# A change to a kernel

A Trainium2 kernel in Tile. Each change is traced through the code before it is run; then its result is given, and at the end why.

## The inputs

From the reference program:

~~~python
D_MODEL = 1024
BATCH = 1
SEQ = 2048
DEPTH = 1
HEAD_DIM = 64
N_SLOTS = 8
GROUP_PATTERNS = ((128, 1), (512, 4), (2048, 16))
N_ATTN_GROUPS = len(GROUP_PATTERNS)
ATTN_WIDTH = N_SLOTS * HEAD_DIM
QKV_WIDTH = N_ATTN_GROUPS * ATTN_WIDTH
BLOCK = 128
SSM_WIDTH = 512
SSM_GROUP = 16
SSM_GROUPS = SSM_WIDTH // SSM_GROUP
SSM_STATE = 64
DT_MIN = 1e-3
DT_MAX = 1e-1
N_BRANCHES = 2
D_IN = 3 * QKV_WIDTH + ATTN_WIDTH + 2 * SSM_WIDTH + N_BRANCHES * D_MODEL
DEEPNORM_ALPHA = (2.0 * DEPTH) ** 0.25
DEEPNORM_BETA = (8.0 * DEPTH) ** -0.25
LN_EPS = 1e-5
kernel_name = "hybrid_dilated_attn_s5_gated_deepnorm"
_drawn_inputs = setup_inputs
def setup_inputs(seed: int = 0) -> dict:
    key = jax.random.key(seed)
    ks = jax.random.split(key, 20)
    f32 = jnp.float32
    def nrm(k, shape, scale):
        return jax.random.normal(k, shape, f32) * scale
    x = jax.random.normal(ks[0], (BATCH, SEQ, D_MODEL), f32)
    w_in = nrm(ks[1], (DEPTH, D_MODEL, D_IN), D_MODEL ** -0.5)
    w_in = w_in.at[:, :, 2 * QKV_WIDTH:3 * QKV_WIDTH].multiply(DEEPNORM_BETA)
    lam_re = -0.5 + nrm(ks[2], (DEPTH, SSM_GROUPS, SSM_STATE), 0.01)
    lam_im = (math.pi * jnp.arange(SSM_STATE, dtype=f32))[None, None, :] + nrm(ks[3], (DEPTH, SSM_GROUPS, SSM_STATE), 0.01)
    log_dt = jax.random.uniform(ks[4], (DEPTH, SSM_GROUPS), f32, math.log(DT_MIN), math.log(DT_MAX))
    b_re = nrm(ks[5], (DEPTH, SSM_GROUPS, SSM_STATE, SSM_GROUP), (2.0 * SSM_GROUP) ** -0.5)
    b_im = nrm(ks[6], (DEPTH, SSM_GROUPS, SSM_STATE, SSM_GROUP), (2.0 * SSM_GROUP) ** -0.5)
    c_re = nrm(ks[7], (DEPTH, SSM_GROUPS, SSM_GROUP, SSM_STATE), (2.0 * SSM_STATE) ** -0.5)
    c_im = nrm(ks[8], (DEPTH, SSM_GROUPS, SSM_GROUP, SSM_STATE), (2.0 * SSM_STATE) ** -0.5)
    d_skip = nrm(ks[9], (DEPTH, SSM_WIDTH), 1.0)
    w_glu = nrm(ks[10], (DEPTH, SSM_WIDTH, SSM_WIDTH), SSM_WIDTH ** -0.5)
    b_glu = nrm(ks[11], (DEPTH, SSM_WIDTH), 0.01)
    w_attn_up = nrm(ks[12], (DEPTH, ATTN_WIDTH, D_MODEL), ATTN_WIDTH ** -0.5)
    w_ssm_up = nrm(ks[13], (DEPTH, SSM_WIDTH, D_MODEL), SSM_WIDTH ** -0.5)
    w_o = nrm(ks[14], (DEPTH, D_MODEL, D_MODEL), DEEPNORM_BETA * D_MODEL ** -0.5)
    ln_g = 1.0 + nrm(ks[15], (DEPTH, D_MODEL), 0.01)
    ln_b = nrm(ks[16], (DEPTH, D_MODEL), 0.01)
    return {"x": x, "w_in": w_in, "lam_re": lam_re, "lam_im": lam_im, "log_dt": log_dt,
            "b_re": b_re, "b_im": b_im, "c_re": c_re, "c_im": c_im, "d_skip": d_skip,
            "w_glu": w_glu, "b_glu": b_glu, "w_attn_up": w_attn_up, "w_ssm_up": w_ssm_up,
            "w_o": w_o, "ln_g": ln_g, "ln_b": ln_b}
def setup_inputs(seed=0):
    import zlib
    import numpy as np
    out = dict(_drawn_inputs(seed))
    spreads = {}
    factors = {'lam_re': 64.0,
     'lam_im': 64.0,
     'log_dt': 64.0,
     'b_re': 64.0,
     'b_im': 64.0,
     'c_re': 64.0,
     'c_im': 64.0,
     'w_glu': 3.421,
     'b_glu': 200.0,
     'ln_g': 187.772,
     'ln_b': 187.404}
    for name, (base, spread) in spreads.items():
        noise = np.random.default_rng([zlib.crc32(name.encode()), seed]).standard_normal(out[name].shape)
        drawn = base * np.exp(spread * noise) if base else spread * noise
        out[name] = __import__('jax').numpy.asarray(drawn.astype(out[name].dtype))
    for name, factor in factors.items():
        out[name] = (out[name] * factor).astype(out[name].dtype)
    return out
~~~

## The kernel

This version passes the check below. Parts that the changes do not touch are left out, as marked.

~~~python
import math
from contextlib import ExitStack
import numpy as np
import concourse.bass as bass
import concourse.tile as tile
from concourse import mybir
from concourse._compat import with_exitstack
F32 = mybir.dt.float32
F32R = mybir.dt.float32r
I32 = mybir.dt.int32
AF = mybir.ActivationFunctionType
OP = mybir.AluOpType
PSUM = bass.MemoryType.PSUM
DRAM = bass.MemoryType.DRAM
LK = 768
SEQ, DM = 2048, 1024
HALF = 1024
NPAIR = 4
# ... lines 19 to 24 left out
def f32_parts(value, bits, count):
    parts, rest = [], value
    for _ in range(count - 1):
        m, e = math.frexp(rest)
        p = math.ldexp(round(math.ldexp(m, bits)), e - bits)
        parts.append(p)
        rest -= p
    parts.append(rest)
    return parts
@with_exitstack
def layer_kernel(ctx, tc, xT, xnat, w_in, w_v, w_up, w_glu, w_o, bglu, lng, lnb,
                 lam_re, lam_im, log_dt, bc_ri, dskip, ident_c, tabs_c, out):
    nc = tc.nc
    V, A, P, T, S = nc.vector, nc.scalar, nc.gpsimd, nc.tensor, nc.sync
    consts = ctx.enter_context(tc.tile_pool(name="consts", bufs=1))
    xpool = ctx.enter_context(tc.tile_pool(name="xpool", bufs=1))
    dram = ctx.enter_context(tc.tile_pool(name="dram", bufs=1, space=DRAM))
    psum = ctx.enter_context(tc.tile_pool(name="psum", bufs=1, space=PSUM))
    wp = ctx.enter_context(tc.tile_pool(name="wp", bufs=1))
# ... lines 44 to 50 left out
        S.dma_start(bgl, bglu)
    def ps_tile(tag, bufs=1):
        return psum.tile([128, 512], F32, name=tag, tag=tag, bufs=bufs)
    uD = dram.tile([512, 16, 128], F32, name="uD")
    yD = dram.tile([512, 16, 128], F32, name="yD")
    attnD = [[dram.tile([128, HALF], F32, name=f"attnD{h}{p}") for p in range(NPAIR)] for h in range(2)]
    zsD = [[dram.tile([128, HALF], F32, name=f"zsD{h}{p}") for p in range(4)] for h in range(2)]
# ... lines 58 to 63 stand in the diff
    carD = [[dram.tile([ncar[g], 128, 4, 128], F32, name=f"carD{p}{g}") for g in range(3)]
            for p in range(NPAIR)]
    X = {}
    def x_tiles(kt):
        X["h", kt] = xpool.tile([128, HALF], F32R, name=f"xh{kt}", tag=f"x{kt}")
        X["l", kt] = xpool.tile([128, HALF], F32R, name=f"xl{kt}", tag=f"x{8 + kt}")
        return X["h", kt], X["l", kt]
    def split_x(kt, raw, parts=1):
        hi, lo = x_tiles(kt)
        for k in range(parts):
            c = slice(k * HALF // parts, (k + 1) * HALF // parts)
            A.copy(hi[:, c], raw[:, c])
            V.tensor_tensor(lo[:, c], raw[:, c], hi[:, c].bitcast(F32), op=OP.subtract)
    def first_x(pool):
        raws = {}
        def load(kt):
            raws[kt] = pool.tile([128, HALF], F32, name="og", bufs=5)
            for c in range(0, HALF, 512 if kt == 0 else HALF):
                n = 512 if kt == 0 else HALF
                S.dma_start(raws[kt][:, c:c + n], xT[0, kt][:, c:c + n])
# ... lines 84 to 87 left out
        for kt in range(8):
            split_x(kt, raws[kt], 1 if kt else 2)
# ... lines 90 to 94 left out
    def next_x(h, last, raws):
        for kt, w in enumerate(last):
            yield 0.15 * w
            if kt:
                split_x(kt - 1, raws[kt - 1])
        split_x(7, raws[7])
    class Weights:
        def __init__(self, plan):
            self.plan, self.raws, self.splits, self.i = plan, [], [], 0
            self.open = False
        def fetch(self, upto):
            while len(self.raws) < min(upto, len(self.plan)):
                src = self.plan[len(self.raws)]
                n = src.shape[1]
                raw = wp.tile([128, HALF], F32, name="wraw", tag="wraw", bufs=2)
                self.raws.append((raw, n))
                if len(self.raws) > 2:
                    A.dma_start(raw[:, :n], src)
        def load_first(self, i, k):
            c = self.cols(i, k)
            S.dma_start(self.raws[i][0][:, c], self.plan[i][:, c])
        def cols(self, i, k):
            n = self.raws[i][1]
            cut = n // 2 if i > 1 else 256
            return slice(cut, n) if k else slice(0, cut)
        def split(self, upto):
            upto = min(upto, len(self.plan))
            self.fetch(upto)
            while len(self.splits) < upto:
                self.begin()
                self.finish()
        def begin(self):
            raw, n = self.raws[len(self.splits)]
            left = len(self.plan) - len(self.splits)
            if left <= 4:
                hi, lo = (mpbox["mp"].tile([128, HALF], F32R, name=f"w{n_}", tag=f"m{2 * left - 1 - k_}")
                          for k_, n_ in enumerate(("hi", "lo")))
            else:
                hi = wp.tile([128, HALF], F32R, name="whi", tag="whi", bufs=2)
                lo = wp.tile([128, HALF], F32R, name="wlo", tag="wlo", bufs=2)
            self.splits.append((hi, lo))
            self.part(0)
        def part(self, k, i=None):
            i = len(self.splits) - 1 if i is None else i
            hi, lo = self.splits[i]
            raw = self.raws[i][0]
            c = self.cols(i, k)
            A.copy(hi[:, c], raw[:, c])
            (V if i < 2 and not k else P).tensor_tensor(lo[:, c], raw[:, c], hi[:, c].bitcast(F32), op=OP.subtract)
            self.open = k == 0
        def finish(self):
            if self.open:
                self.part(1)
# ... lines 148 to 159 left out
    def gemm(wts, nkt, mh, ml, evac, outer=False, w=None, k0=0, banks=None):
        hi, lo = w or wts.take()
        last = 3 * nkt - 1
        lead = k0 == 0
        def mms(ps, t, kt):
            cols = slice(t * 512, (t + 1) * 512)
            wc = slice((k0 + kt) * 128, (k0 + kt + 1) * 128)
            for n, (w, m) in enumerate(((hi, mh), (hi, ml), (lo, mh))):
                T.matmul(ps, w[:, wc], m(kt)[:, cols], start=kt == 0 and n == 0, stop=3 * kt + n == last)
        if outer:
# ... lines 170 to 194 left out
    def xgemm(wts, evac, outer=False):
        banks = (("oa", 1), ("ob", 1)) if outer == "last" else None
        return gemm(wts, 8, lambda k: X["h", k], lambda k: X["l", k], evac, outer, banks=banks)
    def interleave(bulk, bulk_total, side, side_total):
        b = s = 0.0
        bulk_on = side_on = True
        while bulk_on or side_on:
            if side_on and (not bulk_on or s / side_total <= b / bulk_total):
                try:
                    s += next(side)
                except StopIteration:
                    side_on = False
            else:
                try:
                    b += next(bulk)
                except StopIteration:
                    bulk_on = False
    def iter_until(gen, total):
        s = 0.0
        while s < total:
# ... lines 215 to 220 stand in the diff
        next(load)
        wts.load_first(1, 0)
        next(load)
        wts.load_first(0, 1)
        wts.load_first(1, 1)
        wts.begin()
        next(load)
        wts.begin()
        wts.i = 2
        w = wts.splits[:2]
        ps = [[ps_tile(*b) for b in (("proj", 2), ("proj", 2))], [ps_tile(*b) for b in (("oa", 1), ("ob", 1))]]
        def mms(blk, kt):
            wc = slice(kt * 128, (kt + 1) * 128)
            for t in range(2):
                cols = slice(t * 512, (t + 1) * 512)
                for n, (a, m) in enumerate(((0, "h"), (0, "l"), (1, "h"))):
                    T.matmul(ps[blk][t], w[blk][a][:, wc], X[m, kt][:, cols],
                             start=kt == 0 and n == 0, stop=kt == 7 and n == 2)
        order = [(k, b) for k in range(6) for b in range(2)] + [(6, 0), (7, 0), (6, 1), (7, 1)]
        for kt, blk in order:
            if blk == 0 and kt < 7:
                next(load)
            if (kt, blk) == (0, 0):
                for i in range(2):
                    wts.part(1, i)
# ... lines 246 to 256 left out
    def spread(bulk, load, every):
        for n, w in enumerate(bulk):
            if n % every == 0:
                load(n // every)
            yield w
    def chain(gens):
        for g in gens:
# ... lines 264 to 318 stand in the diff
            A.copy(vs, ps)
            A.dma_start(vd[256 * b:256 * b + 256].rearrange("(i k) c -> k i c", i=2), vs)
# ... lines 321 to 326 stand in the diff
                S.dma_start(j.KC[s][:, :n].bitcast(F32),
                            carD[pair][g].rearrange("n k f c -> k n f c")[:, :n, s])
        load_v()
        for k, w in enumerate(xgemm(wts, ev_k)):
            yield w
            if k == 4:
                split_v()
        jobs.append(j)
    def v_gemm(evac):
        w = [wts.take(), None]
        wts.ahead()
        for grp in range(2):
            ps = [ps_tile("proj", 2).rearrange("t (i c) -> t i c", i=2) for _ in range(2)]
            for half_k in range(2):
                if grp == 0 and half_k == 1:
                    w[1] = wts.take()
                for t in range(4):
                    o = ps[t // 2][:, t % 2]
                    for k4 in range(4):
                        kt = 4 * half_k + k4
                        wc = slice(k4 * 256, (k4 + 1) * 256)
                        for n, (m, wx) in enumerate((("h", 0), ("h", 1), ("l", 0))):
                            i = 4 * grp + t
                            T.matmul(o, X[m, kt][:, 128 * i:128 * i + 128], w[half_k][wx][:, wc],
# ... lines 351 to 355 left out
                            if grp == 0:
                                wts.finish()
                        if t == 1:
                            wts.ahead2()
                    if half_k and t % 2:
                        evac(2 * grp + t // 2, ps[t // 2])
# ... lines 362 to 368 stand in the diff
        cst = ap.tile([128, 6, 16], F32, name="cst")
        S.dma_start(cst, bass.AP(tensor=statD[h][pair].tensor, offset=statD[h][pair].offset,
                                 ap=[[16, 128], [2 * HALF, 6], [1, 16]]))
        yield
        nm = cst.rearrange("q (g s) c -> q g s c", g=3)
        M = ap.tile([128, 16], F32, name="cM")
        e = ap.tile([128, 3, 16], F32, name="ce")
        d = ap.tile([128, 3, 16], F32, name="cd")
        V.tensor_tensor(M, nm[:, 0, 0], nm[:, 1, 0], op=OP.min)
        V.tensor_tensor(M, M, nm[:, 2, 0], op=OP.min)
        V.tensor_tensor(e, M[:, None, :].to_broadcast([128, 3, 16]), nm[:, :, 0, :], op=OP.subtract)
        A.activation(e, e, AF.Exp)
        V.tensor_tensor(d, e, nm[:, :, 1, :], op=OP.mult)
# ... lines 382 to 385 left out
        yield
        S.dma_start(bass.AP(tensor=coefD[h][pair].tensor, offset=coefD[h][pair].offset,
                            ap=[[16, 128], [2 * HALF, 3], [1, 16]]), e)
        yield
        yield
        o = [og[pair, g] for g in range(3)]
# ... lines 392 to 398 stand in the diff
                S.dma_start(cB[g][64 * s:64 * s + 64],
                            bass.AP(tensor=coefD[h][pair].tensor,
                                    offset=coefD[h][pair].offset + (2 * g + s) * HALF,
                                    ap=[[0, 64], [1, HALF]]))
        last = h == 1 and pair == NPAIR - 1
        load_coef(0)
        yield
        if last:
            yield
            load_coef(1)
            load_coef(2)
        for g in range(3):
            yield
            P.tensor_tensor(gview(o[g], g), gview(o[g], g), pview(cB[g], g), op=OP.mult)
# ... lines 413 to 424 stand in the diff
        yield
    fins = []
    self_done = object()
    def step_fin():
        for f in list(fins):
            if next(f, self_done) is self_done:
                fins.remove(f)
    def job_attn(ap, j):
        h, pair, g = j.h, j.pair, j.g
        r = DIL[g]
        bias = ap.tile([128, 2, 256], F32, name="bias")
        for s in range(2):
            slope = 2.0 ** (-(2 * pair + s + 1))
            V.tensor_scalar(bias[:, s], tabs[:, 1 if g == 2 else 0], -8.0 * slope * r, None, op0=OP.mult)
        VA, VB = j.VA, j.VB
        def save_car():
            keep = {0: slice(7, 8), 1: slice(1, 8, 2), 2: slice(0, 8)}[g]
            cd = carD[pair][g].rearrange("t k f c -> k t f c")
            S.dma_start(cd[:, :, 0], j.KA.bitcast(F32).rearrange("k (t c) -> k t c", c=128)[:, keep])
            S.dma_start(cd[:, :, 1], j.KB.bitcast(F32).rearrange("k (t c) -> k t c", c=128)[:, keep])
            S.dma_start(cd[:, :, 2], VA[:, keep].bitcast(F32))
            S.dma_start(cd[:, :, 3], VB[:, keep].bitcast(F32))
# ... lines 447 to 459 left out
        def load_k(i):
            if prev[i] == "car" and car_idx[i] + 2 < ncar[g]:
                n = car_idx[i] + 2
                for s in range(2):
                    S.dma_start(j.KC[s][:, n % 2].bitcast(F32), carD[pair][g][n][:, s])
        def load_v(i):
            if 0 <= i < 8 and prev[i] == "car":
                car[i] = ap.tile([128, 2, 128], F32R, name="carv", bufs=2)
                S.dma_start(car[i].bitcast(F32), carD[pair][g][car_idx[i]][:, 2:4])
# ... lines 469 to 471 left out
        KK = (j.KA, j.KB)
        QQ = (j.QA, j.QB)
        VV = (VA, VB)
        og[pair, g] = ap.tile([128, HALF], F32, name="og", bufs=5)
        def scol(i):
            return (i if g != 1 else (i % 2) * 4 + i // 2)
        def scores(i):
            ps2 = [ps_tile("sca"), ps_tile("scb")]
            qc = slice(i * 128, (i + 1) * 128)
            lo = 0 if prev[i] else 128
            ks = []
            for s in range(2):
                if prev[i] == "tile":
                    ks.append(KK[s][:, (i - 1) * 128:(i + 1) * 128])
                elif prev[i] == "car":
                    ks.append(j.KC[s][:, car_idx[i] % 2:i + 3:i + 2 - car_idx[i] % 2])
                else:
                    ks.append(KK[s][:, qc])
# ... lines 490 to 497 stand in the diff
            for s in range(2):
                V.tensor_tensor_reduce(sx[:, s, lo:], ps2[s][:, lo:256], bias[:, s, lo:],
                                       scale=-0.125, scalar=3.0e38, op0=OP.add, op1=OP.min,
                                       accum_out=st[:, 0, s, c:c + 1])
            for s in range(2):
                A.activation(sx[:, s, lo:], sx[:, s, lo:], AF.Exp, scale=-1.0, bias=st[:, 0, s, c:c + 1],
                             accum_out=st[:, 1, s, c:c + 1])
        def transposes(i):
            p3 = ps_tile("tr", 2).rearrange("k (s b c) -> k s b c", s=2, b=2)
            lo = 0 if prev[i] else 1
            for s in range(2):
                for b in range(lo, 2):
                    T.transpose(p3[:, s, b], Sx[i][:, s, b * 128:(b + 1) * 128], ident)
            pos = slice(2 * (i % 2) + lo, 2 * (i % 2) + 2)
            A.copy(PT[:, 0, :, pos], p3[:, :, lo:])
            V.tensor_tensor(PT[:, 1, :, pos], p3[:, :, lo:], PT[:, 0, :, pos].bitcast(F32), op=OP.subtract)
        def pv(i):
            O = ps_tile(("oa", "ob")[i % 2]).rearrange("v (s x n) -> v s x n", s=2, x=2)
            first = True
            for s in range(2):
                for b in range(0 if prev[i] else 1, 2):
                    w = VV[s][:, i] if b else car[i][:, s] if prev[i] == "car" else VV[s][:, i - 1]
                    T.matmul(O[:, s], w, PT[:, :, s, 2 * (i % 2) + b], start=first, stop=False, skip_group_check=True)
                    first = False
            ot = ap.tile([128, 2, 128], F32, name="ot", bufs=2)
            half = (slice(0, 64), slice(64, 128))
            for s in range(2):
                A.copy(ot[half[s]], O[half[1 - s], s])
            for s in range(2):
                V.tensor_tensor(ot[half[s]], O[half[s], s], ot[half[s]], op=OP.add)
            P.tensor_tensor(og[pair, g][:, i * 128:(i + 1) * 128], ot[:, 0], ot[:, 1], op=OP.add)
# ... lines 529 to 543 left out
        if g == 0:
            ps = ps_tile("tr", 2)
            T.transpose(ps[0:32, 0:128], st.rearrange("q a s i -> q (a s i)"), ident)
            st = ap.tile([32, 128], F32, name="sr")
            V.tensor_copy(st, ps[0:32, 0:128])
        fins.append(save_stats(statD[h][pair][g], st, g))
        if g == 2:
            fins.append(fin(ap, h, pair))
        yield 0.2
    def save_stats(dst, st, g):
        yield
        if g == 0:
            S.dma_start(dst.rearrange("a s (i q) -> (a s i) q", q=128), st)
            return
        s4 = st.rearrange("q a s i -> q (a s) i")
        if g == 2:
            S.dma_start(dst.rearrange("a s (q b) -> q (a s) b", b=8), s4)
            return
        for f in range(2):
            S.dma_start(dst.rearrange("a s (f q b) -> q (a s) f b", f=2, b=4)[:, :, f], s4[:, :, 4 * f:4 * f + 4])
    def u_evac(h, b):
        def ev(t, ps):
            ut = wp.tile([128, 512], F32, name="th", tag="th", bufs=2)
            u3 = ut.rearrange("c (p n) -> c p n", p=16)
            A.copy(u3, ps.rearrange("c (n p) -> c p n", p=16))
            n0 = 64 * h + 32 * t
            A.dma_start(uD[b * 128:(b + 1) * 128, :, n0:n0 + 32], u3)
# ... lines 571 to 588 stand in the diff
            V.scalar_tensor_tensor(zt[t], zt[t], 1.0, ps, op0=OP.add, op1=OP.mult)
            if t:
                store(0)
        yield from xgemm(wts, ev, outer)
        store(1)
    def gate_block(h, d, outer=False, early=False):
        box = {}
        def ev(t, ps):
            cols = slice(t * 512, (t + 1) * 512)
            if early:
                zt = wp.tile([128, 512], F32, name="th", tag="th", bufs=2)
                A.activation(zt, ps, AF.Tanh, scale=0.5)
                A.dma_start(gD[h][d][:, cols], zt)
                return
            if t == 0:
                box["g"] = gp.tile([128, HALF], F32, name="gt", tag=f"g{d % 4}")
            A.activation(box["g"][:, cols], ps, AF.Tanh, scale=0.5)
            if t == 1:
                A.dma_start(gD[h][d], box["g"])
        return xgemm(wts, ev, outer)
    plan = []
    for h in range(2):
        plan += [w_in[40 + b] for b in range(4)]
        for pair in range(NPAIR):
            for g in range(3):
                if pair % 2 == 0:
                    plan += [w_v[pair // 2, g, k] for k in range(2)]
                plan += [w_in[12 * m + g * 4 + pair] for m in range(2)]
                if pair % 2:
                    plan.append((w_in[36 + pair - 1], w_in[44 + pair // 2], w_in[36 + pair])[g])
# ... lines 619 to 624 left out
    wts = Weights(plan)
    def drain(g):
        for _ in g:
            pass
    BLK = 48 * 0.216
    G = 32
    def s5_tables(sp):
# ... lines 632 to 638 stand in the diff
            used[i] += n
            return arena[i][:, used[i] - n:used[i]]
        def cut3(k):
            return cut(G * k).rearrange("s (g k) -> s g k", g=G)
        def small():
            return cut(G)
# ... lines 645 to 649 left out
        for nm, src in (("lr", lam_re), ("li", lam_im), ("ld", log_dt)):
            prm[nm] = small()
            S.dma_start(prm[nm], src)
        Q1, Q2, P1, P2 = cut3(8), cut3(8), cut3(9), cut3(9)
        ks = cut(384).rearrange("s (g n w) -> s g n w", g=16, n=8)
# ... lines 655 to 658 left out
        def sub(o, a, b):
            V.tensor_tensor(o, a, b, op=OP.subtract)
        def ts(o, a, s1, op0, s2=None, op1=None):
            if s2 is None:
# ... lines 663 to 665 left out
        def rnd(o, a):
            ts(o, a, 12582912.0, OP.add)
            ts(o, o, 12582912.0, OP.subtract)
# ... lines 669 to 787 left out
        for par in range(2):
            rows = slice(64 * par, 64 * par + 64)
            ev = lambda ap_: ap_[rows].rearrange("s (a b) k -> s a b k", b=2)[:, :, par, 8]
            V.tensor_copy(ks[rows, :, 0, 0], ev(pr))
            V.tensor_copy(ks[rows, :, 0, 1], ev(pi))
        tk = cut(16)
        for n in range(7):
            cmul(ks[:, :, n + 1, 0], ks[:, :, n + 1, 1], ks[:, :, n, 0], ks[:, :, n, 1],
                 ks[:, :, n, 0], ks[:, :, n, 1], tk)
        ts(ks[:, :, :, 2], ks[:, :, :, 1], -1.0, OP.mult)
# ... lines 798 to 802 left out
        S.dma_start(tabD[:, o:], ks.rearrange("s g n w -> s (g n w)"))
    def s5_views(sp):
        tab = sp.tile([128, 1472], F32, name="tab")
        s5_views.tab = tab
        q = lambda a, b: tab[:, a:b].rearrange("s (g k) -> s g k", g=G)
        return (q(0, 256), q(256, 512), q(512, 800), q(800, 1088),
                tab[:, 1088:1472].rearrange("s (g n w) -> s g n w", g=16, n=8))
    with tc.tile_pool(name="ap", bufs=1) as ap:
# ... lines 811 to 817 stand in the diff
            for pair in range(NPAIR):
                for g in range(3):
                    if h or pair or g:
# ... lines 821 to 844 stand in the diff
                yield 1.0
        gates1 = [gate_block(1, d, d == 15 and "last", d < 5) for d in range(16)]
        interleave(chain([zs_block(1, b) for b in range(2, 4)] + gates1[:5]), 7 * BLK, tail(), 34.0)
    gp = ctx.enter_context(tc.tile_pool(name="gp", bufs=1))
    def s5(sp):
        prm = {"dk": sp.tile([128, G], F32, name="p_dk")}
        S.dma_start(prm["dk"], dskip)
        Q1, Q2, P1, P2, ks = s5_views(sp)
        S.dma_start(s5_views.tab, tabD)
        K0D = dram.tile([16, G, 240], F32, name="K0D")
        zt = sp.tile([16, 112], F32, name="zt0")
        V.memset(zt, 0.0)
        S.dma_start(K0D[:, :, 0:112], zt[:, None, :].to_broadcast([16, G, 112]))
        zb = {}
        for nm in ("r0", "i0", "r1", "i1"):
            zb[nm] = sp.tile([128, 192], F32, name="zb" + nm)
            V.memset(zb[nm][:, 0:64], 0.0)
        def setup(c):
            g0 = c * GC
            gs = slice(g0, g0 + GC)
            E = sp.tile([128, GC, 8, 16], F32, name="E")
            E2 = sp.tile([128, GC, 9, 16], F32, name="E2", tag="E2")
            F = sp.tile([128, GC, 9, 16], F32, name="F", bufs=3)
            bc = sp.tile([128, 4, GC, 16], F32, name="p_bc", bufs=2)
            S.dma_start(bc, bc_ri[:, :, gs])
            for k, nm in enumerate(("br", "bi", "cr", "ci")):
                prm[nm] = bc[:, k]
# ... lines 872 to 874 left out
            P.tensor_tensor(E2[:, :, 0:8], bj(Q2, 8), bq(prm["bi"], 8), op=OP.mult)
# ... lines 876 to 879 left out
            P.tensor_tensor(E2, bj(P2, 9), bq(prm["ci"], 9), op=OP.mult)
# ... lines 881 to 886 left out
            MI = sp.tile([128, GC, 128], F32, name="MI", bufs=3)
            MD = sp.tile([128, GC, 128], F32, name="MD", bufs=3)
            for q in range(GC // 4):
                ps = ps_tile("sca")
                for i in range(4):
                    gg = 4 * q + i
                    T.matmul(ps[0:16, i * 128:(i + 1) * 128], E[:, gg, 7, :],
                             F[:, gg, 0:8, :].rearrange("s k c -> s (k c)"), start=True, stop=True)
                k0 = sp.tile([16, 4, 128], F32, name="k0")
                A.copy(k0, ps[0:16].rearrange("c (g m) -> c g m", g=4))
# ... lines 897 to 899 left out
                for i in range(4):
                    gg = 4 * q + i
                    T.transpose(pt[:, i * 128:(i + 1) * 128], E[:, gg].rearrange("s j c -> s (j c)"), ident)
                A.copy(MI[:, 4 * q:4 * q + 4], pt.rearrange("c (g m) -> c g m", g=4))
# ... lines 904 to 913 left out
        def load_u(pg):
            if pg >= 16:
                return
            uT[pg] = sp.tile([128, 2, 2, 128], F32, name="uT", bufs=4)
# ... lines 918 to 921 left out
        def setup_all():
            for c in range(G // GC):
                while c >= front[0] + 3:
                    yield None
                mats[c] = yield from setup(c)
        front = [0]
        st_gen = setup_all()
        def ensure(c):
            while c < G // GC and c not in mats:
                w = next(st_gen, None)
                yield w or 0.0
        def feed():
            w = next(st_gen, None)
            return w or 0.0
        BRI, XSt = {}, {}
        def part_a(pg):
# ... lines 938 to 945 left out
            for i in range(2):
                rows = slice(64 * i, 64 * i + 64)
                src = ps[:, i * 256:(i + 1) * 256].rearrange("s (h n) -> s h n", h=2)
# ... lines 949 to 952 left out
        def part_b(pg):
# ... lines 954 to 981 left out
            for i in range(2):
                rows = slice(64 * i, 64 * i + 64)
# ... lines 984 to 988 left out
            def copies():
                for i in range(2):
                    rows = slice(64 * i, 64 * i + 64)
# ... lines 992 to 1040 left out
    def yprep(h, pool, tag, w, ring):
        c = math.sqrt(0.044715)
        def one(b):
# ... lines 1044 to 1059 left out
            hi = pool.tile([128, HALF], F32R, name=f"yh{b}", tag=f"{tag}{b}")
            lo = pool.tile([128, HALF], F32R, name=f"yl{b}", tag=f"{tag}{4 + b}")
# ... lines 1062 to 1072 left out
    def stage_glu(h, sact, stile, zs, L=V):
        late = []
        def ev_e(e, box):
            def ev(t, ps):
                if t == 0:
                    box["hi"], box["lo"] = stile(e)
                cols = slice(t * 512, (t + 1) * 512)
                th = wp.tile([128, 512], F32, name="th", tag="th", bufs=2)
                z = Y_[h, e][2][:, cols]
                A.activation(th, ps, AF.Tanh, scale=0.5, bias=bgl_h[:, e:e + 1])
                post = [late.pop()()] if late else []
                for f in post:
                    next(f)
                V.scalar_tensor_tensor(th, th, 1.0, z, op0=OP.add, op1=OP.mult)
                V.tensor_tensor(z, th, zs[e][:, cols].bitcast(F32), op=OP.mult)
                for f in post:
                    drain(f)
                def parts():
                    A.copy(box["hi"][:, cols], z)
                    yield
                    L.tensor_tensor(box["lo"][:, cols], z, box["hi"][:, cols].bitcast(F32), op=OP.subtract)
                late.append(parts)
                if t == 1:
                    sact.append((box["hi"], box["lo"]))
# ... lines 1097 to 1101 left out
        drain(late.pop()())
    def load_act(h, act, atag, raws):
        for p in range(NPAIR):
            hi, lo = atag(2 * p, "ah"), atag(2 * p + 1, "al")
# ... lines 1106 to 1109 left out
    def stage_y(h, act, sact, mact, mtag, gtag, ring):
# ... lines 1111 to 1122 left out
        for d, i in units:
# ... lines 1124 to 1127 left out
            src = (act, sact)[i]
# ... lines 1129 to 1153 left out
    V.tensor_scalar(bgl_h, bgl, 0.5, None, op0=OP.mult)
    def token_rows(ap_, h, tt):
        return ap_[1024 * h + 128 * tt:1024 * h + 128 * tt + 128]
    LN = {}
    def load_ln():
        for i, (nm, src) in enumerate((("g", lng), ("b", lnb))):
            LN[nm] = gp.tile([128, DM], F32, name="ln" + nm, tag=f"a{i}")
# ... lines 1161 to 1177 left out
        ps = {}
# ... lines 1179 to 1232 left out
        V.tensor_tensor(t, y, y, op=OP.mult)
        V.tensor_tensor(t, t, ve, op=OP.mult)
        V.tensor_scalar(t, t, -0.5, 1.5, op0=OP.mult, op1=OP.add)
        V.tensor_tensor(o, y, t, op=OP.mult)
# ... lines 1237 to 1256 left out
    def norm_tail(h, tt):
# ... lines 1258 to 1269 left out
        rows = token_rows(out, h, tt)
# ... lines 1271 to 1289 left out
    def s5_side():
        with tc.tile_pool(name="sp", bufs=1) as sp:
            yield from s5(sp)
        mpbox["mp"] = ctx.enter_context(tc.tile_pool(name="mp", bufs=1))
# ... lines 1294 to 1298 left out
    def tags(pool, base, off, dt=F32R):
        return lambda k, nm="ld": pool.tile([128, HALF], dt, name=f"{nm}{k}", tag=f"{base}{off + k}")
    def beside(bulk, side, every=1):
# ... lines 1302 to 1308 left out
    xr, zs, ar = [], {0: [], 1: []}, {0: [], 1: []}
    gates0 = [gate_block(0, d, d == 0) for d in range(16)]
    def load_x0(kt):
        xr.append(gp.tile([128, HALF], F32, name=f"xr{kt}", tag=f"a{kt}"))
# ... lines 1313 to 1333 left out
    drain(beside(stage_glu(1, sact[1], lambda e: (gp.tile([128, HALF], F32R, name=f"sh{e}", tag=f"a{2 * e}"),
# ... lines 1335 to 1339 left out
    drain(sy)
# ... lines 1341 to 1372 left out
    drain(stage_c(0, mact[0], True))
# ... lines 1374 to 1393 left out
    for nm in ("lam_re", "lam_im"):
# ... lines 1395 to 1424 left out
~~~

## The check

Each version is built for the chip and then run in the instruction-level simulator with its race detector on. The run must end, and the outputs must be finite and agree with the reference within bounds. A version can fail by a data race, a semaphore race, a deadlock, NaN or inf, wrong values, a read of memory that it has not written, or a refusal by the build. The simulator fills memory that was never written with NaN and refuses most reads of bytes that still belong to an earlier tile. Tile gives a tile its slot at its first write; tiles of one tag take their slots in the order in which the code first writes them, while other ready work may be reordered; a deadlock over slots is found when the kernel is built.

## Change 1, to the kernel above

~~~diff
--- before.py
+++ after.py
@@ -58,6 +58,7 @@
     gD = [[dram.tile([128, HALF], F32, name=f"gD{h}{d}") for d in range(16)] for h in range(2)]
     tabD = dram.tile([128, 1472], F32, name="tabD")
     vD = [[[dram.tile([HALF, 256], F32, name=f"vD{h}{p}{g}") for g in range(3)] for p in range(2)] for h in range(2)]
+    zaD = [[dram.tile([128, HALF], F32, name=f"zaD{h}{p}") for p in range(NPAIR)] for h in range(2)]
     statD = [[dram.tile([3, 2, 2, HALF], F32, name=f"statD{h}{p}") for p in range(NPAIR)] for h in range(2)]
     coefD = [[dram.tile([3, 2, HALF], F32, name=f"coefD{h}{p}") for p in range(NPAIR)] for h in range(2)]
     ncar = (1, 4, 8)
@@ -215,6 +216,31 @@
             w = next(gen)
             s += w
             yield w
+    LEAD, REST = 3.8, 2.2
+    class Side:
+        def __init__(self, gen):
+            self.gen, self.left = gen, 15.2
+        def __iter__(self):
+            return self
+        def __next__(self):
+            w = next(self.gen)
+            self.left -= w
+            return w
+        def down_to(self, left):
+            while self.left > left + 0.01:
+                w = next(self, None)
+                if w is None:
+                    return
+                yield w
+    def beneath(bulk, bulk_total, before, now):
+        b, top = 0.0, now.left
+        for w in bulk:
+            b += w
+            drain(before.down_to(REST * max(0.0, 1.0 - b / LEAD)))
+            if b > LEAD:
+                drain(before)
+                drain(now.down_to(REST + (top - REST) * max(0.0, 1.0 - (b - LEAD) / (bulk_total - LEAD))))
+        drain(now.down_to(REST))
     def first_blocks(load, evac):
         wts.fetch(2)
         wts.load_first(0, 0)
@@ -264,55 +290,66 @@
             yield from g
     def gdst(ap, g, t):
         n = (1, 4, 8)[g]
-        return ap.rearrange("c (b m) -> c m b", b=n)[:, 512 // n * t:512 // n * (t + 1)]
+        return ap.rearrange("c (b m) -> c b m", b=n)[:, :, 512 // n * t:512 // n * (t + 1)]
+    def gsrc(ap, g):
+        return ap.rearrange("c (m b) -> c b m", b=(1, 4, 8)[g])
     def pview(ap, g):
         return ap.rearrange("c (m b) -> c m b", b=(1, 4, 8)[g])
     def gview(ap, g):
         return ap.rearrange("c (b m) -> c m b", b=(1, 4, 8)[g])
     class Job:
         pass
+    qls = []
+    ql_used = [0]
+    def ql_tiles(ap):
+        if len(qls) < 2:
+            n = len(qls)
+            qls.append([ap.tile([128, HALF], F32R, name=f"QL{s}{n}") for s in "ab"])
+            for s in range(2):
+                P.memset(qls[n][s][64 - 64 * s:128 - 64 * s].bitcast(F32), 0.0)
+        ql_used[0] += 1
+        return qls[(ql_used[0] - 1) % 2]
     def job_proj(ap, wts, h, pair, g):
         j = Job()
         j.h, j.pair, j.g = h, pair, g
-        j.QA = ap.tile([128, HALF], F32R, name="QA", bufs=2)
-        j.QB = ap.tile([128, HALF], F32R, name="QB", bufs=2)
-        j.QL = ap.tile([128, HALF], F32R, name="QL", bufs=2)
-        j.KC = [ap.tile([128, 10, 128], F32R, name=nm, bufs=2) for nm in ("KA", "KB")]
-        j.KA, j.KB = (k[:, 2:].rearrange("k t c -> k (t c)") for k in j.KC)
-        j.VA = ap.tile([128, 8, 128], F32R, name="VA", bufs=2)
-        j.VB = ap.tile([128, 8, 128], F32R, name="VB", bufs=2)
-        vt = ap.tile([128, 8, 128], F32, name="VT", bufs=1)
         odd = pair % 2
         vd = vD[h][pair // 2][g]
         def load_v():
             n = (1, 4, 8)[g]
             w = 8 // n
-            src = vd[:, 128 * odd:128 * odd + 128].rearrange("(i k b) c -> b k i c", b=n, i=w)
-            for b in range(n):
-                S.dma_start(vt[:, w * b:w * b + w], src[b])
+            src = vd.rearrange("(i k b) c -> b k i c", b=n, i=w)
+            for s, dst in enumerate((j.VA, j.VB)):
+                c = 128 * odd + 64 * s
+                for b in range(n):
+                    S.dma_start(dst[:, w * b:w * b + w, 64 - 64 * s:128 - 64 * s].bitcast(F32),
+                                src[b][:, :, c:c + 64])
         def split_v():
-            A.copy(j.VA[:, :, 0:64], vt[:, :, 0:64])
-            A.copy(j.VB[:, :, 64:128], vt[:, :, 64:128])
-            P.tensor_tensor(j.VA[:, :, 64:128], vt[:, :, 0:64], j.VA[:, :, 0:64].bitcast(F32), op=OP.subtract)
-            P.tensor_tensor(j.VB[:, :, 0:64], vt[:, :, 64:128], j.VB[:, :, 64:128].bitcast(F32), op=OP.subtract)
+            for s, dst in enumerate((j.VA, j.VB)):
+                hi, lo = dst[:, :, 64 * s:64 * s + 64], dst[:, :, 64 - 64 * s:128 - 64 * s]
+                A.copy(hi, lo.bitcast(F32))
+                P.tensor_tensor(lo, lo.bitcast(F32), hi.bitcast(F32), op=OP.subtract)
         def ev_q(t, ps):
+            if t == 0:
+                j.QA = ap.tile([128, HALF], F32R, name="QA", bufs=2)
+                j.QB = ap.tile([128, HALF], F32R, name="QB", bufs=2)
+                j.QL = ql_tiles(ap)
             a, b = ps[0:64], ps[64:128]
-            A.copy(gdst(j.QA[0:64], g, t), pview(a, g))
-            A.copy(gdst(j.QB[64:128], g, t), pview(b, g))
-            V.tensor_tensor(gdst(j.QL[0:64], g, t), pview(a, g),
+            A.copy(gdst(j.QA[0:64], g, t), gsrc(a, g))
+            A.copy(gdst(j.QB[64:128], g, t), gsrc(b, g))
+            V.tensor_tensor(gdst(j.QL[0][0:64], g, t), gsrc(a, g),
                             gdst(j.QA[0:64].bitcast(F32), g, t), op=OP.subtract)
-            V.tensor_tensor(gdst(j.QL[64:128], g, t), pview(b, g),
+            V.tensor_tensor(gdst(j.QL[1][64:128], g, t), gsrc(b, g),
                             gdst(j.QB[64:128].bitcast(F32), g, t), op=OP.subtract)
             if t == 1:
                 A.dma_start(j.QA[64:128].bitcast(F32), j.QA[0:64].bitcast(F32))
                 A.dma_start(j.QB[0:64].bitcast(F32), j.QB[64:128].bitcast(F32))
         def ev_k(t, ps):
             a, b = ps[0:64], ps[64:128]
-            A.copy(gdst(j.KA[0:64], g, t), pview(a, g))
-            A.copy(gdst(j.KB[64:128], g, t), pview(b, g))
-            V.tensor_tensor(gdst(j.KA[64:128], g, t), pview(a, g),
+            A.copy(gdst(j.KA[0:64], g, t), gsrc(a, g))
+            A.copy(gdst(j.KB[64:128], g, t), gsrc(b, g))
+            V.tensor_tensor(gdst(j.KA[64:128], g, t), gsrc(a, g),
                             gdst(j.KA[0:64].bitcast(F32), g, t), op=OP.subtract)
-            V.tensor_tensor(gdst(j.KB[0:64], g, t), pview(b, g),
+            V.tensor_tensor(gdst(j.KB[0:64], g, t), gsrc(b, g),
                             gdst(j.KB[64:128].bitcast(F32), g, t), op=OP.subtract)
         def ev_v(b, ps):
             vs = wp.tile([128, 512], F32, name="th", tag="th", bufs=2).rearrange("k (i c) -> k i c", i=2)
@@ -321,6 +358,10 @@
         if not odd:
             yield from v_gemm(ev_v)
         yield from xgemm(wts, ev_q)
+        j.KC = [ap.tile([128, 10, 128], F32R, name=nm, bufs=2) for nm in ("KA", "KB")]
+        j.KA, j.KB = (k[:, 2:].rearrange("k t c -> k (t c)") for k in j.KC)
+        j.VA = ap.tile([128, 8, 128], F32R, name="VA", bufs=2)
+        j.VB = ap.tile([128, 8, 128], F32R, name="VB", bufs=2)
         if h:
             n = min(2, ncar[g])
             for s in range(2):
@@ -362,7 +403,6 @@
                     yield 6 * 0.216
     jobs = []
     og = {}
-    zsil = {}
     def fin(ap, h, pair):
         yield
         yield
@@ -392,7 +432,7 @@
         cB = {}
         def load_coef(g):
             if last:
-                cB[g] = ap.tile([128, HALF], F32, name="cB" + "012"[g], tag=("QA", "QB", "QL")[g], bufs=2)
+                cB[g] = ap.tile([128, HALF], F32, name="cB" + "012"[g], tag=("QA", "QB", "VA")[g], bufs=2)
             else:
                 cB[g] = ap.tile([128, HALF], F32, name="cB")
             for s in range(2):
@@ -413,12 +453,14 @@
             if g < 2 and not last:
                 yield
                 load_coef(g + 1)
+        zl = ap.tile([128, HALF], F32, name="cB")
+        S.dma_start(zl, zaD[h][pair])
         yield
         for g in (1, 2):
             P.tensor_tensor(pview(o[0], g), pview(o[0], g), gview(o[g], g), op=OP.add)
             yield
             yield
-        V.scalar_tensor_tensor(o[0], o[0], 4.0, zsil[pair], op0=OP.mult, op1=OP.mult)
+        V.scalar_tensor_tensor(o[0], o[0], 4.0, zl, op0=OP.mult, op1=OP.mult)
         yield
         yield
         S.dma_start(attnD[h][pair], o[0])
@@ -490,8 +532,7 @@
             for s in range(2):
                 T.matmul(ps2[s][:, lo:256], QQ[s][:, qc], ks[s], start=True, stop=False)
             for s in range(2):
-                rows = slice(64 * s, 64 * s + 64)
-                T.matmul(ps2[s][:, lo:256], j.QL[rows, qc], ks[s][rows], start=False, stop=True)
+                T.matmul(ps2[s][:, lo:256], j.QL[s][:, qc], ks[s], start=False, stop=True)
             sx = ap.tile([128, 2, 256], F32, name="Sx", bufs=2)
             Sx[i] = sx
             c = scol(i)
@@ -571,18 +612,14 @@
         return ev
     def u_block(h, b, outer=False):
         return xgemm(wts, u_evac(h, b), outer)
-    def za_block(ap, pair):
-        def ev(t, ps):
-            if t == 0:
-                zsil[pair] = ap.tile([128, HALF], F32, name="zs", bufs=1)
-            zt = wp.tile([128, 512], F32, name="th", tag="th", bufs=2)
-            A.activation(zt, ps, AF.Tanh, scale=0.5)
-            V.scalar_tensor_tensor(zsil[pair][:, t * 512:(t + 1) * 512], zt, 1.0, ps, op0=OP.add, op1=OP.mult)
-        return xgemm(wts, ev)
+    def za_block(h, pair):
+        return z_block(zaD[h][pair])
     def zs_block(h, b, outer=False):
+        return z_block(zsD[h][b], outer)
+    def z_block(dst, outer=False):
         zt = {}
         def store(t):
-            A.dma_start(zsD[h][b][:, t * 512:(t + 1) * 512], zt[t])
+            A.dma_start(dst[:, t * 512:(t + 1) * 512], zt[t])
         def ev(t, ps):
             zt[t] = wp.tile([128, 512], F32, name="th", tag="th", bufs=2)
             A.activation(zt[t], ps, AF.Tanh, scale=0.5)
@@ -632,7 +669,8 @@
         yield 0.01
         prm = {}
         big = sp.tile([128, 2, HALF], F32, name="PT")
-        arena = [big[:, k] for k in range(2)] + [sp.tile([128, HALF], F32, name=nm, bufs=1) for nm in ("zs", "cB")]
+        arena = [big[:, k] for k in range(2)] + [sp.tile([128, HALF], F32, name="arena", tag=nm, bufs=n)
+                                                for nm, n in (("QA", 2), ("cB", 1))]
         used = [0] * 4
         def cut(n):
             i = min(k for k in range(4) if used[k] + n <= HALF)
@@ -811,7 +849,7 @@
         ub = [u_block(0, b) for b in range(2, 4)]
         interleave(chain([first_blocks(first_x(ap), [u_evac(0, b) for b in range(2)])] + ub
                          + [job_proj(ap, wts, 0, 0, 0)]), 8 * BLK, s5_tables(ap), 29.0)
-        pend = None
+        pend, rest = None, Side(iter(()))
         for h in range(2):
             bulk = [u_block(1, b, b == 0) for b in range(4)] if h else []
             n = len(bulk)
@@ -821,24 +859,28 @@
                         bulk.append(job_proj(ap, wts, h, pair, g))
                         n += 2 if pair % 2 else 4
                     if pair % 2:
-                        bulk.append(zs_block(h, pair // 2) if g == 1 else za_block(ap, pair - 1 + g // 2))
+                        bulk.append(zs_block(h, pair // 2) if g == 1 else za_block(h, pair - 1 + g // 2))
                         n += 1
                     if pend is None:
                         drain(chain(bulk))
                     else:
-                        interleave(chain(bulk), n * BLK, pend, 16.0)
-                    pend = job_attn(ap, jobs.pop())
+                        beneath(chain(bulk), n * BLK, rest, pend)
+                        rest = pend
+                    pend = Side(job_attn(ap, jobs.pop()))
                     bulk, n = [], 0
             if h == 0:
                 raws = []
-                for kt, tag in enumerate(("QA", "QB", "QL", "KA", "KB", "VA", "VB", "og")):
+                drain(rest)
+                rest = Side(iter(()))
+                for kt, tag in enumerate(("QA", "QB", "cB", "KA", "KB", "VA", "VB", "og")):
                     n = 1280 if tag[0] == "K" else HALF
-                    raws.append(ap.tile([128, n], F32, name=f"xr{kt}", tag=tag, bufs=5 if tag == "og" else 2)[:, :HALF])
+                    raws.append(ap.tile([128, n], F32, name=f"xr{kt}", tag=tag, bufs={"og": 5, "cB": 1}.get(tag, 2))[:, :HALF])
                 part = iter_until(pend, 3.0)
                 zs = [zs_block(0, b, b == 3 and "last") for b in range(2, 4)]
                 interleave(chain([spread(zs[0], lambda k: S.dma_start(raws[k], xT[1, k]), 1), next_x(1, zs[1], raws)]),
                            1.2 * BLK, part, 3.0)
         def tail():
+            yield from rest
             yield from pend
             while fins:
                 step_fin()
~~~

### Trace

1. Hunks in order.
   - `zaD`: eight DRAM tiles `[128, HALF]`.
   - `Side`, `beneath`, `LEAD, REST = 3.8, 2.2`: emission order of attention against projection.
   - `gdst`/`gsrc`: axis order of the Q and K evacuations.
   - `ql_tiles`: four lasting tiles QLa0, QLb0, QLa1, QLb1, half zeroed; tag QL is gone.
   - `job_proj`: QA, QB made in `ev_q`; KC, VA, VB after the Q gemm; VT removed, V loaded into VA/VB.
   - `fin`: third coefficient moves to tag VA; `zl` on tag cB read from `zaD`.
   - `scores`: low-part matmul takes all 128 rows.
   - `za_block`/`z_block`: z goes to DRAM; tag zs removed.
   - `s5_tables`: arena on tags QA and cB.
   - Main loop and tail: `rest`/`pend`, and `xr2` on tag cB.

2. Space per partition. QL had 2 x 4096 bytes and now has 4 x 4096, up 8192. VT (4096) and zs (4096) go. Net zero. No shape in QA, cB or VA exceeds the earlier one.

3. Evacuation shapes. For g=1, t=1: `gdst` gives `[64, 4, 128]`, columns b*256+128+m. `gsrc` of a 512-column bank gives `[64, 4, 128]`, element m*4+b. The former `c m b` form paired the same elements. g=2 gives `[64, 8, 64]`; g=0 gives `[64, 1, 512]`. VectorE still has one PSUM input.

4. QL content. For s=0, `qls[n][s][64 - 64 * s:128 - 64 * s]` zeroes rows 64 to 127 and `ev_q` writes rows 0 to 63. For s=1 it is the reverse. KA has its high part in rows 0 to 63 and the low part above; KB is mirrored. So `T.matmul(..., j.QL[s][:, qc], ks[s], ...)` adds Qlo times Khi plus zero times finite Klo, which equals the former product. Carried K columns come from `carD[pair][g]` with all 128 rows. Could the zeros be lost on reuse? Later jobs write only the live half, and the four names have one slot each with no later tile. The memset goes through a F32 view in SBUF, legal for GpSimd.

5. QL is not rotated, so a write for job n+1 emitted before the last scores of job n-1 would put new data under an old reader, in program order. Is that possible? Bulk n+1 runs `beneath(chain(bulk), ..., rest, pend)` with rest = attention n-1, about 2.2 left. `drain(before)` comes once b > 3.8. Even pairs run `v_gemm` first: 16 yields of 1.296, far past 3.8. Odd pairs start with `xgemm(wts, ev_q)`. The gemm's yield lines are left out, but `spread(zs[0], lambda k: S.dma_start(raws[k], ...), 1)` loads eight `raws`, one per yield, so an ordinary xgemm has 8 yields for 48 matmuls, 6 each. Its t=0 half has 24 matmuls; after three yields b = 3.888 > 3.8 and `before` is drained. `ev_q(0, ps)` needs the fourth set of matmuls, so it is emitted after that drain. The write follows every read of n-1.

6. The turns of the loop. Job 0 uses pair 0 of `qls`, job 1 pair 1, job 2 pair 0; at job 2 rest is attention 0, drained in v_gemm. At the end of h=0, rest is attention 10 and `drain(rest)` completes it. Job 12 writes pair 0, last read by attention 10; attention 11 reads pair 1. Job 13 has attention 11 as `before`, again drained in v_gemm. No overlap in emission remains.

7. Slot waits. QA, QB, KA, KB, VA, VB have 2 slots: job n+1 takes what n-1 held, whose readers are all emitted by then, so ACT and SP queues wait only on earlier instructions. Arena: one QA tile beside job 0's QA makes two; job 1's QA waits for arena readers, all emitted in that first `interleave`. `xr0` takes the slot of job 10 while job 11 holds the other.

8. cB with one slot. `load_coef(0)`, multiply, load 1, multiply, load 2, multiply, then `zl`. The `zl` DMA waits on the GpSimd multiply emitted just before it. `xr2` comes after `drain(rest)`. Could `fin` of pair 2 still hold a cB tile? og has 5 slots: three for pair 2, then (3,0), (3,1); og (3,2) needs fin(2) past its first add, later than `zl`'s load, but og (3,2) is written only after `xr2`, so this does not settle it. fin's number of yields is unchanged and attentions still run one after another, though the step_fin calls lie in lines left out. In the last fin, tags QA, QB, VA are free after `yield from rest; yield from pend`.

9. `zaD` writers before readers. za of pair 0 is in the bulk of (1,0), where attention (0,2) is `now` and stops near 2.2 left. fin(0) is appended at that attention's end, and `zl` comes more than ten steps later, in the (1,1) bulk or after. za 1 is in bulk (1,2), with fin(1) after (2,0). za 2 is in bulk (3,0) and za 3 in (3,2), both ahead of their fins. `store(1)` runs inside the generator before the bulk ends. Each name `zaD[h][pair]` matches writer and reader, so the RAW order over the DRAM tile is tracked. The Trainium skill requires a completion wait between such DMAs; the tile dependency supplies it.

10. V load. For g=2, n=8, w=1: `src[b]` is `[128, 1, 256]`, sliced to 64 columns, into `dst[:, b:b+1, 64:128]` for VA. `A.copy(hi, lo.bitcast(F32))` rounds into 0:64, and GpSimd replaces lo by lo minus hi in place at the same addresses. VB is mirrored. c = 128*odd + 64*s reaches at most 192 to 255. The copy reads lo before the subtraction overwrites it, a tracked WAR.

11. PSUM and generators. `zs[1]` with "last" holds oa/ob while `part` runs `iter_until(pend, 3.0)`, the same first 3.0 of the attention; `Side.__next__` only counts. No leftover pv interferes, since rest is drained first. `Side(iter(()))` ends at once, `down_to` catches the end with None, and `yield from rest` accepts a `Side`. th: `zt[0]` and `zt[1]` fill two slots, each stored by ACT before another th tile.

12. Forecast: no fault was found. The riskiest access is the V write into the lasting QL tiles; it comes after `if b > LEAD: drain(before)`, with 3.888 reached ahead of `ev_q(0)`. The residue is in hidden lines of gemm and job_attn. The version is expected to pass.

Verdict before the run: it passes the check (chance of passing: 83 in 100).

### Result

The version passed the check. It also gave the right result on a Trainium2 chip.

## Why change 1 passed

A near version deadlocked:

~~~text
DeadlockException: Deadlock detected!
Tile zs_3593 (needed by I-3596, InstTensorScalarPtr from kernel.py::605) is waiting for a slot of tag 'zs' (without tag= or offset=, a tile's tag is its name) of pool 'ap' (bufs=1); all of that tag's slots are held by zs_2665.
If the tiles on a line above must be live at the same time, raise bufs= for their tag or give some of them another tag.
  line 1449, in kernel: with tile.TileContext(nc) as tc:
~~~

From that version to this one (the hunks that bear on the fault; 9 others are left out):

~~~diff
--- before.py
+++ after.py
@@ -59,4 +59,5 @@
     tabD = dram.tile([128, 1472], F32, name="tabD")
     vD = [[[dram.tile([HALF, 256], F32, name=f"vD{h}{p}{g}") for g in range(3)] for p in range(2)] for h in range(2)]
+    zaD = [[dram.tile([128, HALF], F32, name=f"zaD{h}{p}") for p in range(NPAIR)] for h in range(2)]
     statD = [[dram.tile([3, 2, 2, HALF], F32, name=f"statD{h}{p}") for p in range(NPAIR)] for h in range(2)]
     coefD = [[dram.tile([3, 2, HALF], F32, name=f"coefD{h}{p}") for p in range(NPAIR)] for h in range(2)]
@@ -216,5 +217,5 @@
             s += w
             yield w
-    LEAD, REST = 5.2, 2.2
+    LEAD, REST = 3.8, 2.2
     class Side:
         def __init__(self, gen):
@@ -388,5 +404,4 @@
     jobs = []
     og = {}
-    zsil = {}
     def fin(ap, h, pair):
         yield
@@ -439,4 +454,6 @@
                 yield
                 load_coef(g + 1)
+        zl = ap.tile([128, HALF], F32, name="cB")
+        S.dma_start(zl, zaD[h][pair])
         yield
         for g in (1, 2):
@@ -444,5 +461,5 @@
             yield
             yield
-        V.scalar_tensor_tensor(o[0], o[0], 4.0, zsil[pair], op0=OP.mult, op1=OP.mult)
+        V.scalar_tensor_tensor(o[0], o[0], 4.0, zl, op0=OP.mult, op1=OP.mult)
         yield
         yield
@@ -597,16 +613,12 @@
     def u_block(h, b, outer=False):
         return xgemm(wts, u_evac(h, b), outer)
-    def za_block(ap, pair):
-        def ev(t, ps):
-            if t == 0:
-                zsil[pair] = ap.tile([128, HALF], F32, name="zs", bufs=1)
-            zt = wp.tile([128, 512], F32, name="th", tag="th", bufs=2)
-            A.activation(zt, ps, AF.Tanh, scale=0.5)
-            V.scalar_tensor_tensor(zsil[pair][:, t * 512:(t + 1) * 512], zt, 1.0, ps, op0=OP.add, op1=OP.mult)
-        return xgemm(wts, ev)
+    def za_block(h, pair):
+        return z_block(zaD[h][pair])
     def zs_block(h, b, outer=False):
+        return z_block(zsD[h][b], outer)
+    def z_block(dst, outer=False):
         zt = {}
         def store(t):
-            A.dma_start(zsD[h][b][:, t * 512:(t + 1) * 512], zt[t])
+            A.dma_start(dst[:, t * 512:(t + 1) * 512], zt[t])
         def ev(t, ps):
             zt[t] = wp.tile([128, 512], F32, name="th", tag="th", bufs=2)
@@ -847,5 +860,5 @@
                         n += 2 if pair % 2 else 4
                     if pair % 2:
-                        bulk.append(zs_block(h, pair // 2) if g == 1 else za_block(ap, pair - 1 + g // 2))
+                        bulk.append(zs_block(h, pair // 2) if g == 1 else za_block(h, pair - 1 + g // 2))
                         n += 1
                     if pend is None:
~~~

The easiest place to break is the life of the attention gate z. In the near version, `zsil[pair] = ap.tile([128, HALF], F32, name="zs", bufs=1)` holds one pair's z until the final `V.scalar_tensor_tensor` in `fin`. The message says that tile zs_3593, needed by I-3596, waits for the one slot of tag 'zs', held by zs_2665.

Under `beneath`, an attention's last part runs in the next bulk. `fin` is appended only when the g == 2 attention ends, so it starts later than it did under `interleave`. The pair is likely z of pair 1 against z of pair 0: z 0 is made in bulk (1,0), z 1 in bulk (1,2), and `fin(0)` starts only in bulk (1,1). The message names no pair, and the `step_fin` calls are left out.

The rule comes from the message and the check's text: a one-slot tag cannot take its next tile while the release of the old one lies behind that write.

`return z_block(zaD[h][pair])` removes this. Each half goes through a short `th` tile to a DRAM tile of its own per half and pair, so a later z waits for no earlier `fin`. The `zl` load in `fin` comes after that write. `zl` then shares tag cB, after the coefficient multiplies are emitted.

The trace in hindsight. The forecast was right. Step 9 comes closest: it shows writer before reader for each `zaD` tile. It does not say that the one-slot `zs` wait is gone, which is what the near run shows.



Step 5 rested on inferred gemm yields: 3 x 1.296 = 3.888 passes 3.8. With the near version's 5.2, four give 5.184, so the drain would come only at the fifth, after `ev_q(0)`. No run shown here pairs 5.2 with lasting QL tiles.

Step 8 is incomplete: xr2 needs the last read of `zl`, not only its load, and the `step_fin` calls are left out. The pass settles that no cB deadlock occurs. The chip result was also right.

To carry over. When attention work is deferred into a later projection bulk, check for each one-slot tile it reads last that this read is emitted before the next tile of the tag is written. A z kept in its own DRAM tile and reloaded in `fin` removes that wait.
